# A change to a kernel

A Trainium2 kernel in Tile. Each change is traced through the code before it is run; then its result is given, and at the end why.

## The inputs

From the reference program:

~~~python
D_MODEL = 1024
BATCH = 1
SEQ = 256
DEPTH = 2
CHUNK = 64
Q_BLOCK = 128
SSD_HEADS = 8
SSD_HEAD_DIM = 64
SSD_WIDTH = SSD_HEADS * SSD_HEAD_DIM
SSD_GROUPS = 2
SSD_STATE = 128
SSD_CONV = 4
SSD_CHUNK = CHUNK
DIFF_HEADS = 4
DIFF_HEAD_DIM = 64
DIFF_V_DIM = 2 * DIFF_HEAD_DIM
DIFF_WIDTH = DIFF_HEADS * DIFF_V_DIM
ROT_DIM = DIFF_HEAD_DIM // 4
ROPE_THETA = 500000.0
MIX_WIDTH = SSD_WIDTH + DIFF_WIDTH
CONV_CH = SSD_WIDTH + 2 * SSD_GROUPS * SSD_STATE
QK_WIDTH = DIFF_HEADS * 2 * DIFF_HEAD_DIM
IN_SPLITS = (SSD_WIDTH, SSD_WIDTH + CONV_CH, SSD_WIDTH + CONV_CH + SSD_HEADS,
             SSD_WIDTH + CONV_CH + SSD_HEADS + QK_WIDTH,
             SSD_WIDTH + CONV_CH + SSD_HEADS + 2 * QK_WIDTH)
IN_COLS = SSD_WIDTH + CONV_CH + SSD_HEADS + 2 * QK_WIDTH + DIFF_WIDTH
D_FF = 2816
FFN_RES_WEIGHT = 0.5
DEEPNORM_ALPHA = (2 * DEPTH) ** 0.25
DEEPNORM_BETA = (8 * DEPTH) ** -0.25
N_SUB = 3
LN_EPS = 1e-5
~~~

The reference program's inputs, by name, type and shape:

~~~text
x: float32 [1, 256, 1024]
c: float32 [1, 1024]
positions: int32 [1, 256]
w_ada: float32 [2, 1024, 9216]
b_ada: float32 [2, 9216]
w_ffn_in: float32 [2, 2, 1024, 5632]
w_ffn_out: float32 [2, 2, 2816, 1024]
w_in: float32 [2, 1024, 3080]
conv_w: float32 [2, 4, 1024]
conv_b: float32 [2, 1024]
dt_bias: float32 [2, 8]
a_log: float32 [2, 8]
d_skip: float32 [2, 8]
ssd_norm_w: float32 [2, 512]
diff_lambda: float32 [2, 4, 64]
subln_w: float32 [2, 128]
w_out: float32 [2, 1024, 1024]
ln_g: float32 [2, 3, 1024]
ln_b: float32 [2, 3, 1024]
~~~

## The kernel

This version passes the check below. Parts that the changes do not touch are left out, as marked.

~~~python
import math
from contextlib import ExitStack
import numpy as np
import concourse.bass as bass
import concourse.tile as tile
from concourse import mybir
from concourse.masks import make_identity
from concourse._compat import with_exitstack
F32 = mybir.dt.float32
F32R = mybir.dt.float32r
I32 = mybir.dt.int32
AF = mybir.ActivationFunctionType
ALU = mybir.AluOpType
AX = mybir.AxisListType
PSUM = bass.MemoryType.PSUM
P = 128
D = 1024
KT = D // P
SEQ = 256
T = SEQ // P
DEPTH = 2
DFF = 2816
BC = 256
NB = DFF // BC
N_SUB = 3
ALPHA = (2 * DEPTH) ** 0.25
EPS = 1e-5
HEADS = 8
HD = 64
CHUNK = 64
ROPE_THETA = 500000.0
# ... lines 32 to 39 stand in the diff
    ctx: ExitStack,
    tc: tile.TileContext,
    x_in: bass.AP,
    c_in: bass.AP,
    positions: bass.AP,
    w_ada: bass.AP,
    b_ada: bass.AP,
# ... lines 47 to 61 left out
):
    nc = tc.nc
    V, S, G, PE = nc.vector, nc.scalar, nc.gpsimd, nc.tensor
    cp = ctx.enter_context(tc.tile_pool(name="cp", bufs=1))
    wp = ctx.enter_context(tc.tile_pool(name="wp", bufs=NW))
    rp = ctx.enter_context(tc.tile_pool(name="rp", bufs=NRAW))
    hp = ctx.enter_context(tc.tile_pool(name="hp", bufs=NDEF + LAG))
    tp = ctx.enter_context(tc.tile_pool(name="tp", bufs=2))
    sm = ctx.enter_context(tc.tile_pool(name="sm", bufs=3))
    pacc = ctx.enter_context(tc.tile_pool(name="pacc", bufs=2, space=PSUM))
    pgu = ctx.enter_context(tc.tile_pool(name="pgu", bufs=2, space=PSUM))
    pms = ctx.enter_context(tc.tile_pool(name="pms", bufs=2, space=PSUM))
    def wtile(shape, name, dt=F32):
        return wp.tile([P] + list(shape), dt, tag="w", name=name)
    def mps(name):
        return pms.tile([P, 512], F32, tag="ms", name=name)
    def gps(name):
        return pgu.tile([P, 512], F32, tag="gu", name=name)
    def aps(name):
        return pacc.tile([P, D], F32, tag="acc", name=name)
    def f(ap):
        return ap.bitcast(F32)
    def mm3(o, lh, ll, rh, rl, first, last):
        PE.matmul(o, lhsT=lh, rhs=rh, start=first, stop=False)
        PE.matmul(o, lhsT=lh, rhs=rl, start=False, stop=False)
        PE.matmul(o, lhsT=ll, rhs=rh, start=False, stop=last)
    def split(src, hi, lo):
        S.copy(hi, src)
        V.tensor_tensor(lo, src, f(hi), op=ALU.subtract)
    ident = cp.tile([P, P], F32, name="ident")
    make_identity(nc, ident)
    ones = cp.tile([P, P], F32, name="ones")
    G.memset(ones, 1.0)
    tri = cp.tile([P, P], F32, name="tri")
    G.affine_select(out=tri, in_=ones, compare_op=ALU.is_ge, fill=0.0, base=0,
                    pattern=[[1, P]], channel_multiplier=-1)
    gtm = cp.tile([P, P], F32, name="gtm")
    G.affine_select(out=gtm, in_=ones, compare_op=ALU.is_gt, fill=0.0, base=0,
                    pattern=[[-1, P]], channel_multiplier=1)
    neghalf = cp.tile([P, 16], F32, name="neghalf")
    G.memset(neghalf, -0.5)
    xs = cp.tile([P, T, D], F32, name="xs")
    uH = cp.tile([P, T, KT, P], F32R, name="uH")
    uL = cp.tile([P, T, KT, P], F32R, name="uL")
    def rstd(ms, n, name):
        r = sm.tile([P, 16], F32, tag="rs", name=name)
        G.tensor_tensor(r[:, :n], ms, neghalf[:, :n], op=ALU.pow)
        return r
    items = []
    pos = {"load": 0, "hi": 0, "lo": 0}
    raws, tiles, done = {}, {}, {}
    late = []
    def plan(kind, key, src):
        done[kind, key] = 2 * len(items) + 2
        items.append((kind, key, src))
    def issue_loads(upto):
        while pos["load"] < min(upto, len(items)):
            kind, key, src = items[pos["load"]]
            shape = [P, KT, BC] if kind == "cols" else [P, 2, D]
            raw = rp.tile(shape, F32, tag="raw", name=f"raw_{key}")
# ... lines 122 to 127 stand in the diff
        return raws[i][:, 4 * h:4 * h + 4, :] if kind == "cols" else raws[i][:, h, :]
    def hi_step():
# ... lines 130 to 136 stand in the diff
        hi = wtile(shape, f"h{key}_{h}", F32R)
        lo = wtile(shape, f"l{key}_{h}", F32R)
        tiles.setdefault((kind, key), []).append((hi, lo))
        S.copy(hi, raw_half(n))
        pos["hi"] += 1
        return True
    def hi(n):
        for _ in range(n):
            if pos["hi"] >= 2 * len(items) or pos["hi"] >= 2 * pos["load"] or not hi_step():
                return
    def step(n=1):
        for _ in range(n):
            k = pos["lo"]
            if k >= 2 * len(items):
                return
# ... lines 152 to 160 stand in the diff
                ht, lt = tiles[kind, key][h]
                V.tensor_tensor(lt, raw_half(k), f(ht), op=ALU.subtract)
            pos["lo"] += 1
            if h == 1:
                issue_loads(i + 1 + NRAW)
    def upto(kind, key):
        step(done[kind, key] - pos["lo"])
    def take(kind, key):
        upto(kind, key)
        return tiles.pop((kind, key))
    def flush():
        while late:
            late.pop(0)()
    cT = cp.tile([P, KT], F32, name="cT")
    bcol = []
    def setup_cond():
        crow = tp.tile([KT, P], F32, tag="row8", name="crow", bufs=1)
        nc.sync.dma_start(crow, c_in.rearrange("o (k p) -> (o k) p", p=P))
        brs = []
        for l in range(DEPTH):
            br = tp.tile([72, P], F32, tag=f"brow{l}", name=f"br{l}", bufs=1)
            brs.append(br)
            nc.sync.dma_start(br, b_ada[l].rearrange("(r p) -> r p", p=P))
        for t in range(T):
            nc.sync.dma_start(xs[:, t, :], x_in[0, t * P:(t + 1) * P, :])
        issue_loads(NRAW)
        pc = mps("pc")
        PE.transpose(pc[:, :KT], crow, ident[:KT, :KT])
        S.activation(cT, pc[:, :KT], AF.Silu)
        for l in range(DEPTH):
            pb = mps(f"pb{l}")
            PE.transpose(pb[:, :72], brs[l], ident[:72, :72])
            bt = cp.tile([P, 72], F32, name=f"bcol{l}")
# ... lines 194 to 201 stand in the diff
        return [(l, 3 * s + 2, q) for q in range(4)]
    def ada_step(key, raw, k):
        l, ch, q = key
        kt = 2 * q + k
        s, w = divmod(ch, 3)
        if kt == 0:
            adas[l, ch] = wtile([D], f"ada{l}_{ch}")
            if w == 2:
                G.memset(adas[l, ch], 0.0)
                nc.sync.dma_start(adas[l, ch][0:1, :], b_ada[l, ch * D:(ch + 1) * D].unsqueeze(0))
        acc = adas[l, ch]
        if kt == 0 and w < 2:
            V.tensor_scalar(acc, raw, cT[:, 0:1], None, op0=ALU.mult)
        else:
# ... lines 216 to 221 stand in the diff
            gr = wtile([D], f"gate{l}_{s}")
            gates[l, s] = gr
            half = 1.0 if s == 1 else 0.5
            for h in range(2):
                pp = mps(f"pg{l}_{s}_{h}")
# ... lines 227 to 320 stand in the diff
                fn()
        return gap
    H1 = lambda: hi(1)
    H2 = lambda: hi(2)
    ST = lambda: step(1)
    def form_a(o, t, w):
        for kt in range(KT):
            wh, wl = w[kt // 4]
            mm3(o, uH[:, t, kt, :], uL[:, t, kt, :], wh[:, kt % 4, :], wl[:, kt % 4, :], kt == 0, kt == KT - 1)
    def form_b(o, w, j):
        sl = slice(j * P, (j + 1) * P)
        for kt in range(KT):
            wh, wl = w[kt // 4]
            mm3(o, wh[:, kt % 4, sl], wl[:, kt % 4, sl], uH[:, :, kt, :], uL[:, :, kt, :], kt == 0, kt == KT - 1)
    class Ffn:
        def __init__(self, l, s, ada):
# ... lines 337 to 341 left out
            self.ada = list(ada)
        def plan_in(self, b):
            plan("cols", f"g{self.nm}_{b}", self.win[:, b * BC:(b + 1) * BC])
            plan("cols", f"u{self.nm}_{b}", self.win[:, DFF + b * BC:DFF + (b + 1) * BC])
        def plan_out(self, b):
            plan("rows", f"o{self.nm}_{b}", self.wout[b * BC:(b + 1) * BC, :])
        def plan(self):
            for b in range(NA):
                self.plan_in(b)
        def plan_rest(self):
            n = NB - NA - 1
            for b in range(NA, NB):
                self.plan_in(b)
                if b == NA:
                    for k in range(NA):
                        self.plan_out(k)
                else:
                    self.plan_out(b - 1)
                i = b - NA
                m = len(self.ada)
                lo_, hi_ = m * min(i, n) // n, m * min(i + 1, n) // n
                for a in self.ada[lo_:hi_]:
                    plan_ada(*a)
                self.mark = getattr(self, "mark", {})
                self.mark[b] = 2 * len(items)
            self.plan_out(NB - 1)
        def weights(self, b):
            return take("cols", f"g{self.nm}_{b}"), take("cols", f"u{self.nm}_{b}")
# ... lines 370 to 372 left out
        def evac(self, o, name):
            sg = tp.tile([P, BC], F32, tag="sg", name="sg" + name)
            S.activation(sg, o[:, 0:BC], AF.Silu)
# ... lines 376 to 378 left out
        def mm_a(self, t, b):
            if b not in self.wa:
                self.wa[b] = self.weights(b)
            o = gps(f"oa{self.nm}_{t}{b}")
# ... lines 383 to 385 left out
        def evac_a(self, t, b):
            self.oa[t, b] = self.evac(self.oa[t, b], f"a{self.nm}_{t}{b}")
        def turn_a(self, t, b):
            hf = self.oa.pop((t, b))
# ... lines 390 to 392 left out
            pt = mps(f"ph{self.nm}_{t}{b}")
            for j in range(2):
                PE.transpose(pt[:, j * P:(j + 1) * P], hf[:, j * P:(j + 1) * P], ident)
            ptv = pt[:, 0:BC].rearrange("p (j c) -> p j c", j=2)
            split(ptv, hH[:, :, t * P:(t + 1) * P], hL[:, :, t * P:(t + 1) * P])
        def start(self):
            for b in range(NA):
# ... lines 400 to 406 stand in the diff
                self.wos[b] = take("rows", f"o{self.nm}_{b}")
# ... lines 408 to 414 stand in the diff
        def out_both(self, b, j):
            self.out_mm(0, b, j)
            if b < NB - NDEF:
                self.out_mm(1, b, j)
        def rest(self, nxt):
            w0 = self.mark[NA]
            seq = [(1, b) for b in range(NA)]
            ev = [(0, b) for b in range(1, NA)] + seq
            prev = (0, 0)
            for i, (t, b) in enumerate(seq):
                self.mm_a(t, b)
                self.turn_a(*prev)
                self.evac_a(*ev[i])
                prev = ev[i]
                step((w0 - pos["lo"]) * (i + 1) // (len(seq) + 1))
                flush()
            for e in ev[len(seq):]:
                self.turn_a(*prev)
                self.evac_a(*e)
# ... lines 434 to 436 left out
            upto("rows", f"o{self.nm}_{0}")
# ... lines 438 to 440 left out
            rows = None
            for b in range(NA, NB):
                step(self.mark[b] - pos["lo"])
                w = self.weights(b)
                self.htile(b)
                if b == NB - 1:
                    rows = ln_rows(self.l, self.s)
                    target = done["rows", f"o{self.nm}_{b}"] + (4 if nxt else 0)
                else:
                    target = self.mark[b + 1]
                for j in range(2):
                    step((target - pos["lo"] + 1 - j) // (2 - j))
                    o = gps(f"ob{self.nm}_{b}{j}")
                    form_b(o[:, 0:BC], w[0], j)
                    form_b(o[:, BC:2 * BC], w[1], j)
                    self.out_both(b - 1, j)
                    hf = self.evac(o, f"b{self.nm}_{b}{j}")
# ... lines 458 to 468 stand in the diff
                return
            finish(self.l, self.s, 0, self.accs[0], rows, gaps({0: [H2], 1: [H1], 2: [ST], 3: [ST], 4: [ST], 5: [ST]}))
            nxt.start()
            finish(self.l, self.s, 1, self.accs[1], rows, gaps(nxt.gap1()))
    inv2pi = 1.0 / (2.0 * math.pi)
    cs_t = cp.tile([P, T, 2, 8], F32, name="cs_t")
    lam_t = cp.tile([P, DEPTH], F32, name="lam_t")
    nega = cp.tile([P, DEPTH * HEADS], F32, name="nega")
    dtb = cp.tile([P, DEPTH * HEADS], F32, name="dtb")
    dsk = cp.tile([P, DEPTH * HEADS], F32, name="dsk")
    def setup_mixer():
        inv = np.float32(ROPE_THETA) ** (-np.arange(8, dtype=np.float32) * np.float32(2.0) / np.float32(16))
        posi = sm.tile([P, T], I32, tag="posi", name="posi", bufs=1)
        for t in range(T):
            nc.sync.dma_start(posi[:, t:t + 1], positions[0:1, t * P:(t + 1) * P].rearrange("o p -> p o"))
        posf = sm.tile([P, T], F32, tag="posf", name="posf", bufs=1)
        V.tensor_copy(posf, posi)
        ang = sm.tile([P, T, 8], F32, tag="ang", name="ang", bufs=1)
        for j in range(8):
            V.tensor_scalar(ang[:, :, j], posf, float(inv[j]), None, op0=ALU.mult)
        MAGIC = 12582912.0
        kk = sm.tile([P, T, 8], F32, tag="kk", name="kk", bufs=1)
        V.tensor_scalar(kk, ang, inv2pi, None, op0=ALU.mult)
        V.tensor_scalar(kk, kk, MAGIC, None, op0=ALU.add)
        V.tensor_scalar(kk, kk, MAGIC, None, op0=ALU.subtract)
        c1 = 6.28125
        c2 = float(np.float32(np.float32((2 * math.pi - c1) * 2 ** 20).astype(np.int32)) / 2 ** 20)
        c3 = 2 * math.pi - c1 - c2
        for cc in (c1, c2, c3):
            V.scalar_tensor_tensor(ang, kk, -cc, ang, op0=ALU.mult, op1=ALU.add)
        V.tensor_scalar(ang, ang, 3.1415925, -3.1415925, op0=ALU.min, op1=ALU.max)
        S.activation(cs_t[:, :, 1, :], ang, AF.Sin)
        sh = sm.tile([P, T, 8], F32, tag="sh", name="sh", bufs=1)
        S.activation(sh, ang, AF.Sin, scale=0.5)
        V.tensor_tensor(sh, sh, sh, op=ALU.mult)
        V.tensor_scalar(cs_t[:, :, 0, :], sh, -2.0, 1.0, op0=ALU.mult, op1=ALU.add)
        nc.sync.dma_start(nega, a_log.rearrange("l h -> (l h)").partition_broadcast(P))
        nc.sync.dma_start(dtb, dt_bias.rearrange("l h -> (l h)").partition_broadcast(P))
        nc.sync.dma_start(dsk, d_skip.rearrange("l h -> (l h)").partition_broadcast(P))
        lt = wtile([DEPTH * 2, 2, 64], "dl")
        nc.sync.dma_start(lt.rearrange("p a b d -> p (a b d)"),
                          diff_lambda.rearrange("l r d -> (l r d)").partition_broadcast(P))
        S.activation(nega, nega, AF.Exp)
        V.tensor_scalar(nega, nega, -1.0, None, op0=ALU.mult)
        V.tensor_scalar(dsk, dsk, 0.5, None, op0=ALU.mult)
        V.tensor_tensor(lt[:, :, 0, :], lt[:, :, 0, :], lt[:, :, 1, :], op=ALU.mult)
        le = sm.tile([P, DEPTH * 2], F32, tag="le", name="le", bufs=1)
        V.tensor_reduce(le, lt[:, :, 0, :], axis=AX.X, op=ALU.add)
        S.activation(le, le, AF.Exp)
        for l in range(DEPTH):
            li = 0.8 - 0.6 * math.exp(-0.3 * l)
            V.tensor_tensor(lam_t[:, l:l + 1], le[:, 2 * l + 1:2 * l + 2], le[:, 2 * l:2 * l + 1], op=ALU.subtract)
# ... lines 521 to 527 stand in the diff
            self.qk = None
        def plan_cols(self, key, c0):
            plan("cols", key + self.nm, self.win[:, c0:c0 + BC])
        def plan(self):
# ... lines 532 to 543 stand in the diff
                plan("rows", f"w{q}{self.nm}", self.wo2d[q * 256:(q + 1) * 256, :])
        def proj(self, i, t):
            o = gps(f"oqk{self.nm}_{t}{i}")
            for j in range(2):
                k = 2 * i + j
                if k not in self.w:
                    self.w[k] = take("cols", f"qk{k}{self.nm}")
                form_a(o[:, j * BC:(j + 1) * BC], t, self.w[k])
            self.o[i, t] = o
        def evac(self, i, t):
            S.copy(self.qk[i][:, t, :], self.o.pop((i, t)))
        def start(self):
            self.qk = [wtile([T, 512], f"qk{self.nm}_{i}") for i in range(2)]
            for i in range(2):
                self.proj(i, 0)
        def gap1(self):
            return {1: [H1], 2: [lambda: self.evac(0, 0)], 3: [ST], 4: [ST]}
        def rest(self, nxt):
            mixer(self, nxt)
    def mixer(mx_, nxt):
        l, qk, nm = mx_.l, mx_.qk, mx_.nm
# ... lines 565 to 567 left out
        cvr = tp.tile([40, P], F32, tag="cvr", name="cvr" + nm, bufs=1)
        nc.sync.dma_start(cvr[0:32, :], conv_w[l].rearrange("i (c p) -> (i c) p", p=P))
        nc.sync.dma_start(cvr[32:40, :], conv_b[l].rearrange("(c p) -> c p", p=P))
        wdt = sm.tile([P, KT, HEADS], F32, tag="wdt", name="wdt" + nm, bufs=1)
        nc.sync.dma_start(wdt, win[:, DT0:DT0 + HEADS].rearrange("(k p) c -> p k c", p=P))
        snw = tp.tile([P, 512], F32, tag="snw", name="snw" + nm, bufs=1)
        nc.sync.dma_start(snw, ssd_norm_w[l].partition_broadcast(P))
        sbw = tp.tile([P, P], F32, tag="sbw", name="sbw" + nm, bufs=1)
        nc.sync.dma_start(sbw, subln_w[l].partition_broadcast(P))
        qkT = [wtile([4, SEQ], f"qkT{nm}_{i}") for i in range(2)]
        qT, kT = qkT
        def rope(i, t):
            qv = qk[i][:, t, :].rearrange("p (m d) -> p m d", m=8)
            tr = sm.tile([P, 4, 8, 8], F32, tag="rope", name=f"rope{nm}_{i}{t}", bufs=1)
            co = cs_t[:, t, 0, :].unsqueeze(1).broadcast_to([P, 8, 8])
            si = cs_t[:, t, 1, :].unsqueeze(1).broadcast_to([P, 8, 8])
# ... lines 584 to 590 left out
        def turn_qk(i, t):
            pt = mps(f"pqk{nm}_{i}{t}")
# ... lines 593 to 619 left out
        wdh = sm.tile([P, KT, HEADS], F32R, tag="wdh", name="wdh" + nm, bufs=1)
# ... lines 621 to 627 left out
        def sx(name):
            return sm.tile(bcs, F32, tag="sx", name=name + nm, bufs=6)
# ... lines 630 to 673 left out
        at = {}
        def scores_mm(t):
            nk = (t + 1) * P
            if t == 0:
                sc = aps(f"sc{nm}_0").rearrange("p (j h k) -> p j h k", j=2, h=4)
                scv = [sc[:, 0], sc[:, 1]]
            else:
                scv = [aps(f"sc{nm}_1{j}").rearrange("p (h k) -> p h k", h=4) for j in range(2)]
            at[t] = scv
            for j in range(2):
                for h in range(4):
                    PE.matmul(scv[j][:, h, :], lhsT=qT[64 * j:64 * j + 64, h, t * P:(t + 1) * P],
                              rhs=kT[64 * j:64 * j + 64, h, 0:nk], start=True, stop=True)
        def softmax(t):
            nk = (t + 1) * P
            scv = at[t]
            pr = [wtile([4, nk], f"pr{nm}_{t}{j}") for j in range(2)]
            mx = sm.tile([P, 8], F32, tag="mx", name=f"mx{nm}_{t}", bufs=2)
            ssum = sm.tile([P, 8], F32, tag="ss", name=f"ss{nm}_{t}", bufs=2)
            for j in range(2):
                V.memset(scv[j][0:CHUNK, :, nk - CHUNK:nk], -1e30)
                V.tensor_reduce(mx[:, 4 * j:4 * j + 4], scv[j], axis=AX.X, op=ALU.max)
                V.tensor_scalar(mx[:, 4 * j:4 * j + 4], mx[:, 4 * j:4 * j + 4], -0.125, None, op0=ALU.mult)
                for h in range(4):
                    S.activation(pr[j][:, h, :], scv[j][:, h, :], AF.Exp, bias=mx[:, 4 * j + h:4 * j + h + 1],
                                 scale=0.125, accum_out=ssum[:, 4 * j + h:4 * j + h + 1])
            at[t] = pr, ssum
# ... lines 701 to 709 left out
        def turn_a(t):
            aT = wtile([T, 4, P], f"aT{nm}_{t}")
            for kt in range(t + 1):
                pt = mps(f"paT{nm}_{t}{kt}")
# ... lines 714 to 717 left out
        def av(t, vt):
# ... lines 719 to 724 left out
            sq = wtile([512], f"sqo{nm}_{t}")
# ... lines 726 to 745 left out
        def gram():
            g_ = wtile([2, 3, P], "gm" + nm)
            for g in range(2):
                Bt, Ct = xcb[:, g, :], xcb[:, 2 + g, :]
                pg = mps(f"pgm{nm}_{g}")
# ... lines 751 to 758 left out
        def turn_x(t):
            pt = mps(f"pxs{nm}_{t}")
# ... lines 761 to 784 left out
        def carry():
# ... lines 786 to 793 left out
            V.tensor_tensor(xk[:, 1, :], xk[:, 1, :], yo, op=ALU.add)
        yvt = []
        def y_mm(t):
            mt = ssd.pop(t)
            pd = mps(f"pd{nm}_{t}")
            for h in range(HEADS):
                PE.matmul(pd[:, h * HD:(h + 1) * HD], lhsT=mt[:, h, :], rhs=xd[:, t, h * HD:(h + 1) * HD],
                          start=True, stop=True)
            if not yvt:
                yvt.append(wtile([T, 512], "yv" + nm))
            V.tensor_tensor(yvt[0][:, t, :], pd, xk[:, t, :], op=ALU.add)
        def gate_z(t):
            o = zv.pop(("z", t))
            yv = yvt[0][:, t, :]
            zt = wtile([512], f"zt{nm}_{t}")
            S.activation(zt, o, AF.Tanh, scale=0.5)
            V.scalar_tensor_tensor(zt, zt, 1.0, o, op0=ALU.add, op1=ALU.mult)
            V.tensor_tensor(yv, yv, zt, op=ALU.mult)
            sy = sm.tile([P, 2], F32, tag="sy", name=f"sy{nm}_{t}")
            for g in range(2):
                gs = slice(g * 256, (g + 1) * 256)
                S.activation(zt[:, gs], yv[:, gs], AF.Square, accum_out=sy[:, g:g + 1])
            V.tensor_scalar(sy, sy, 0.25 / 256.0, EPS, op0=ALU.mult, op1=ALU.add)
            r = rstd(sy, 2, f"ry{nm}_{t}")
            y = yc(t, 0)
            for g in range(2):
                gs = slice(g * 256, (g + 1) * 256)
                V.scalar_tensor_tensor(y[:, gs], yv[:, gs], r[:, g:g + 1], snw[:, gs], op0=ALU.mult, op1=ALU.mult)
        def to_feature(t, half):
            y = yc(t, half)
            pt = mps(f"py{nm}_{t}{half}")
            for k in range(4):
                PE.transpose(pt[:, k * P:(k + 1) * P], y[:, k * P:(k + 1) * P], ident)
            split(pt.rearrange("p (k c) -> p k c", k=4), uH[:, t, 4 * half:4 * half + 4, :],
                  uL[:, t, 4 * half:4 * half + 4, :])
        wo = {}
        accs = {}
        def proj(t, half):
            if t not in accs:
                accs[t] = aps(f"acc{nm}_{t}")
            for k in range(4 * half, 4 * half + 4):
                if k // 2 not in wo:
                    wo[k // 2] = take("rows", f"w{k // 2}{nm}")
                wh, wl = wo[k // 2][k % 2]
                for h in range(2):
                    cs = slice(h * 512, (h + 1) * 512)
                    mm3(accs[t][:, cs], uH[:, t, k, :], uL[:, t, k, :], wh[:, cs], wl[:, cs],
                        half == 1 and k == 4, half == 0 and k == 3)
        mx_.proj(0, 1)
        pcv = mps("pcv" + nm)
        PE.transpose(pcv[:, :40], cvr, ident[:40, :40])
        V.tensor_copy(cv.rearrange("p a b -> p (a b)"), pcv[:, :40])
        V.tensor_scalar(snw, snw, 0.5, None, op0=ALU.mult)
        V.tensor_scalar(sbw, sbw, 1.0 - lam_init, None, op0=ALU.mult)
        split(wdt, wdh, wdl)
        rope(0, 0)
        mx_.evac(1, 0)
        turn_qk(0, 0)
        step(2)
        rope(1, 0)
        mx_.proj(1, 1)
        mx_.w = {}
        turn_qk(1, 0)
        mx_.evac(0, 1)
        rope(0, 1)
        step(2)
        dtp = dt_mm()
        mx_.evac(1, 1)
        rope(1, 1)
        xbc_mm(2)
        turn_qk(0, 1)
        turn_qk(1, 1)
        dt_finish(*dtp)
        step(2)
        xbc_evac(2)
        scores_mm(0)
        xbc_mm(3)
        softmax(0)
        step(2)
        xbc_evac(3)
        scores_mm(1)
        xbc_mm(0)
        cums()
        softmax(1)
        step(2)
        xbc_evac(0)
        gm = gram()
        xbc_mm(1)
        seg_pre(0)
        combine(0)
        step(2)
        xbc_evac(1)
        turn_a(0)
        seg(0)
        tok_mm("v", 0)
        vt = wtile([T, 512], "vt" + nm)
        seg_pre(1)
        seg_mul(0)
        combine(1)
        S.copy(vt[:, 0, :], zv.pop(("v", 0)))
        turn_x(0)
        turn_x(1)
        step(2)
        seg(1)
        y_mm(0)
        tok_mm("v", 1)
        seg_mul(1)
        turn_a(1)
        S.copy(vt[:, 1, :], zv.pop(("v", 1)))
        av(0, vt)
        carry()
        step(2)
        y_mm(1)
        upto("cols", f"z0{nm}")
        tok_mm("z", 0)
        flush()
        av(1, vt)
        gate_z(0)
        to_feature(0, 1)
        step(2)
        tok_mm("z", 1)
        to_feature(1, 1)
        upto("rows", f"w3{nm}")
        gate_z(1)
        proj(0, 1)
        to_feature(0, 0)
        rows = ln_rows(l, s)
        proj(0, 0)
        to_feature(1, 0)
        proj(1, 1)
        proj(1, 0)
        step(4)
# ... lines 926 to 957 stand in the diff
def kernel(**inputs):
    import numpy as _np
    import concourse.bacc as _bacc
    import concourse.tile as _tile
    from concourse import mybir as _mybir
    from concourse.bass_utils import run_bass_kernel_spmd as _run
    nc = _bacc.Bacc("TRN2", target_bir_lowering=False, num_devices=1)
    arrays, args = {}, []
    for name in _INS:
        a = _np.ascontiguousarray(inputs[name])
        arrays[f"in_{name}_dram"] = a
        args.append(nc.dram_tensor(f"in_{name}_dram", a.shape, _mybir.dt.from_np(a.dtype), kind="ExternalInput").ap())
    for i, (shape, dtype) in enumerate(_OUTS):
        dt = _mybir.dt.from_np(_np.dtype(dtype))
        args.append(nc.dram_tensor(f"out_{i}_dram", shape, dt, kind="ExternalOutput").ap())
# ... lines 973 to 977 left out
~~~

## The check

Each version is built for the chip and then run in the instruction-level simulator with its race detector on. The run must end, and the outputs must be finite and agree with the reference within bounds. A version can fail by a data race, a semaphore race, a deadlock, NaN or inf, wrong values, a read of memory that it has not written, or a refusal by the build. The simulator fills memory that was never written with NaN and refuses most reads of bytes that still belong to an earlier tile. Tile gives a tile its slot at its first write; tiles of one tag take their slots in the order in which the code first writes them, while other ready work may be reordered; a deadlock over slots is found when the kernel is built. The race detector takes semaphore waits and drains, with what follows from them, as order. Queue order serves between TensorE's matmuls and transposes, except in the row-tile case below; on another engine it does not order a compute instruction's write after an earlier compute instruction's read, whatever the distance. It also counts as data races, when nothing orders them, two engines on one PSUM bank and 32-partition quadrant, reads included; two matmuls from different row tiles of one tiling mode into one bank and quadrant; and two Pool instructions in which different Q7 cores both read or both write the same 16 partitions, the cores being counted from each operand's start partition. A wait on an engine's compute instruction covers its earlier compute instructions. Most reads of SBUF or PSUM bytes last written under another tensor's name are refused, padding included.

## Change 1, to the kernel above

~~~diff
--- before.py
+++ after.py
@@ -32,8 +32,8 @@
 Z0, X0, DT0, Q0, K0, V0 = 0, 512, 1536, 1544, 2056, 2568
 NA = 2
 NDEF = 3
-NW = 31
-NRAW = 3
+NW = 26
+NRAW = 4
 LAG = 1
 @with_exitstack
 def kernel_body(
@@ -122,6 +122,13 @@
             nc.sync.dma_start(raw, src.rearrange("(k p) c -> p k c", p=P))
             raws[pos["load"]] = raw
             pos["load"] += 1
+    sel = []
+    for h in range(2):
+        sl = cp.tile([P, P], F32, name=f"sel{h}")
+        G.memset(sl, 0.0)
+        G.memset(sl[32 * h:32 * h + 2, :], 1.0)
+        G.memset(sl[64 + 32 * h:65 + 32 * h, :], 1.0)
+        sel.append(sl)
     def raw_half(n):
         i, h = divmod(n, 2)
         kind = items[i][0]
@@ -130,7 +137,7 @@
         n = pos["hi"]
         i, h = divmod(n, 2)
         kind, key, _ = items[i]
-        if kind == "ada":
+        if kind in ("ada", "adp"):
             return False
         issue_loads(i + 1)
         shape = [4, BC] if kind == "cols" else [D]
@@ -152,9 +159,9 @@
             i, h = divmod(k, 2)
             kind, key, _ = items[i]
             issue_loads(i + 1)
-            if kind == "ada":
+            if kind in ("ada", "adp"):
                 pos["hi"] = max(pos["hi"], k + 1)
-                ada_step(key, raw_half(k), h)
+                (ada_step if kind == "ada" else adp_step)(key, raw_half(k), h)
             else:
                 if pos["hi"] <= k:
                     hi_step()
@@ -194,8 +201,8 @@
             V.tensor_copy(bt, pb[:, :72])
             bcol.append(bt)
     mods, gates, adas = {}, {}, {}
-    def plan_ada(l, ch, q):
-        plan("ada", (l, ch, q), w_ada[l, q * 256:(q + 1) * 256, ch * D:(ch + 1) * D])
+    def plan_ada(l, ch, q, pe=False):
+        plan("adp" if pe else "ada", (l, ch, q), w_ada[l, q * 256:(q + 1) * 256, ch * D:(ch + 1) * D])
     def plan_mod(l, s):
         return [(l, 3 * s + w, q) for w in range(2) for q in range(4)]
     def plan_gate(l, s):
@@ -216,6 +223,56 @@
             V.scalar_tensor_tensor(acc, raw, cT[:, kt:kt + 1], acc, op0=ALU.mult, op1=ALU.add)
         if kt == KT - 1:
             late.append(lambda: ada_post(l, s, w, adas.pop((l, ch))))
+    adp = {"free": None}
+    def adp_step(key, raw, k):
+        l, ch, q = key
+        kt = 2 * q + k
+        s, w = divmod(ch, 3)
+        if kt == 0:
+            if adp["free"] is None:
+                two = aps(f"adp{l}_{ch}")
+                adp[l, ch], adp["free"] = two[:, 0:512], two[:, 512:1024]
+            else:
+                adp[l, ch], adp["free"] = adp["free"], None
+            V.memset(adp[l, ch], 0.0)
+        pa = adp[l, ch]
+        for h in range(2):
+            j = 32 * (2 * k + h)
+            PE.matmul(pa[j:j + 1, :], lhsT=cT[:, kt:kt + 1], rhs=raw[:, h * 512:(h + 1) * 512],
+                      start=(q == 0), stop=(q == 3), tile_position=(0, j))
+        if kt == KT - 1:
+            late.append(lambda: adp_post(l, s, w, adp.pop((l, ch))))
+    def adp_post(l, s, w, pa):
+        ch = 3 * s + w
+        cpy = wtile([512], f"adc{l}_{ch}")
+        S.copy(cpy, pa)
+        if w == 2:
+            gr = wtile([D], f"gate{l}_{s}")
+            gates[l, s] = gr
+            half = 1.0 if s == 1 else 0.5
+            for h in range(2):
+                c0 = ch * D + h * 512
+                nc.sync.dma_start(cpy[32 * h + 1:32 * h + 2, :], b_ada[l, c0:c0 + 512].unsqueeze(0))
+            for h in range(2):
+                pp = mps(f"pg{l}_{s}_{h}")
+                PE.matmul(pp, lhsT=sel[h], rhs=cpy, start=True, stop=True)
+                V.tensor_scalar(gr[:, h * 512:(h + 1) * 512], pp, 1.0, half, op0=ALU.add, op1=ALU.mult)
+            return
+        pp = mps(f"pm{l}_{ch}")
+        for k in range(KT):
+            PE.matmul(pp[:, k:k + 1], lhsT=cpy[:, (k % 4) * P:(k % 4 + 1) * P], rhs=sel[k // 4][:, 0:1],
+                      start=True, stop=True)
+        mod_cols(l, s, w, pp)
+    def mod_cols(l, s, w, pp):
+        ch = 3 * s + w
+        if w == 0:
+            mods[l, s] = sm.tile([P, 2, KT], F32, tag="mod", name=f"mod{l}_{s}", bufs=3)
+        md = mods[l, s]
+        bc = bcol[l][:, ch * KT:(ch + 1) * KT]
+        if w == 0:
+            V.tensor_tensor(md[:, 0, :], pp[:, :KT], bc, op=ALU.add)
+        else:
+            V.scalar_tensor_tensor(md[:, 1, :], pp[:, :KT], 1.0, bc, op0=ALU.add, op1=ALU.add)
     def ada_post(l, s, w, acc):
         ch = 3 * s + w
         if w == 2:
@@ -227,94 +284,109 @@
                 PE.matmul(pp, lhsT=ones, rhs=acc[:, h * 512:(h + 1) * 512], start=True, stop=True)
                 V.tensor_scalar(gr[:, h * 512:(h + 1) * 512], pp, 1.0, half, op0=ALU.add, op1=ALU.mult)
             return
-        if w == 0:
-            mods[l, s] = sm.tile([P, 2, KT], F32, tag="mod", name=f"mod{l}_{s}", bufs=3)
-        md = mods[l, s]
         pp = mps(f"pm{l}_{ch}")
         for k in range(KT):
             PE.matmul(pp[:, k:k + 1], lhsT=acc[:, k * P:(k + 1) * P], rhs=ones[:, 0:1], start=True, stop=True)
-        bc = bcol[l][:, ch * KT:(ch + 1) * KT]
-        if w == 0:
-            V.tensor_tensor(md[:, 0, :], pp[:, :KT], bc, op=ALU.add)
-        else:
-            V.scalar_tensor_tensor(md[:, 1, :], pp[:, :KT], 1.0, bc, op0=ALU.add, op1=ALU.add)
+        mod_cols(l, s, w, pp)
+    HALF = (slice(0, 512), slice(512, 1024))
+    def add2(a2, name):
+        nm_ = sm.tile([P, 1], F32, tag="nm", name="nm" + name)
+        V.tensor_scalar(nm_, a2[:, 0:1], a2[:, 1:2], -1.0 / D, op0=ALU.add, op1=ALU.mult)
+        return nm_
+    def sum_sq(src, nmean, junk, name):
+        ss = sm.tile([P, 2], F32, tag="css", name="ss" + name)
+        for h in range(2):
+            S.activation(junk[:, HALF[h]], src[:, HALF[h]], AF.Square, bias=nmean, accum_out=ss[:, h:h + 1])
+        return ss
     def rstd_of(ss, name):
-        ve = sm.tile([P, 1], F32, tag="ve", name="ve" + name)
-        V.tensor_scalar(ve, ss, 1.0 / D, EPS, op0=ALU.mult, op1=ALU.add)
-        return rstd(ve, 1, "r" + name)
-    def neg_mean(sm_, name):
-        nm_ = sm.tile([P, 1], F32, tag="nm", name="nm" + name)
-        V.tensor_scalar(nm_, sm_, -1.0 / D, None, op0=ALU.mult)
-        return nm_
-    def centred_sq(src, nmean, junk, name):
-        ss = sm.tile([P, 1], F32, tag="css", name="ss" + name)
-        S.activation(junk, src, AF.Square, bias=nmean, accum_out=ss)
-        return ss
-    def modulate(l, s, t, nmean, junk, gap):
-        md = mods[l, s]
+        ve = sm.tile([P, 2], F32, tag="ve", name="ve" + name)
+        V.tensor_scalar(ve[:, 0:1], ss[:, 0:1], ss[:, 1:2], 1.0 / D, op0=ALU.add, op1=ALU.mult)
+        V.tensor_scalar(ve[:, 1:2], ve[:, 0:1], EPS, None, op0=ALU.add)
+        return rstd(ve[:, 1:2], 1, "r" + name)
+    def standardise(l, s, t, nmean, ss, gap, turn):
         nm = f"m{l}_{s}_{t}"
-        ss = centred_sq(xs[:, t, :], nmean, junk, nm)
-        gap(2)
         r = rstd_of(ss, nm)
         gap(3)
         xn = wtile([D], "xn" + nm)
         pts = []
         for h in range(2):
-            hs = slice(512 * h, 512 * (h + 1))
-            V.tensor_scalar(xn[:, hs], xs[:, t, hs], nmean[:, 0:1], r[:, 0:1], op0=ALU.add, op1=ALU.mult)
-            pt = mps(f"pt{nm}_{h}")
+            V.tensor_scalar(xn[:, HALF[h]], xs[:, t, HALF[h]], nmean[:, 0:1], r[:, 0:1], op0=ALU.add, op1=ALU.mult)
+            pt = turn(h)
             pts.append(pt)
             for k in range(4):
                 kk = 4 * h + k
                 PE.transpose(pt[:, k * P:(k + 1) * P], xn[:, kk * P:(kk + 1) * P], ident)
         gap(4)
+        return pts
+    def modulate(l, s, t, pts, gap):
+        md = mods[l, s]
+        nm = f"m{l}_{s}_{t}"
         for h in range(2):
             u = tp.tile([P, 4, P], F32, tag="u", name=f"u{nm}_{h}")
             for k in range(4):
                 kk = 4 * h + k
-                S.activation(u[:, k, :], pts[h][:, k * P:(k + 1) * P], AF.Identity,
-                             bias=md[:, 0, kk:kk + 1], scale=md[:, 1, kk:kk + 1])
+                src = pts[h][:, k * P:(k + 1) * P]
+                if k < 2:
+                    S.activation(u[:, k, :], src, AF.Identity, bias=md[:, 0, kk:kk + 1], scale=md[:, 1, kk:kk + 1])
+                else:
+                    V.tensor_scalar(u[:, k, :], src, md[:, 1, kk:kk + 1], md[:, 0, kk:kk + 1],
+                                    op0=ALU.mult, op1=ALU.add)
             split(u, uH[:, t, 4 * h:4 * h + 4, :], uL[:, t, 4 * h:4 * h + 4, :])
             gap(5 + h)
-    def modulate_first(t, gap):
+    def first_stats(t):
         nm = f"i{t}"
-        s1 = sm.tile([P, 1], F32, tag="s1", name="s1" + nm)
-        V.tensor_reduce(s1, xs[:, t, :], axis=AX.X, op=ALU.add)
-        nmean = neg_mean(s1, nm)
-        modulate(0, 0, t, nmean, aps("jk" + nm), gap)
+        s1 = sm.tile([P, 2], F32, tag="s1", name="s1" + nm)
+        for h in range(2):
+            V.tensor_reduce(s1[:, h:h + 1], xs[:, t, HALF[h]], axis=AX.X, op=ALU.add)
+        nmean = add2(s1, nm)
+        two = aps("pt" + nm)
+        ss = sum_sq(xs[:, t, :], nmean, two, nm)
+        return standardise(0, 0, t, nmean, ss, gaps({}), lambda h: two[:, HALF[h]])
     def ln_rows(l, s):
         lg = wtile([D], f"lg{l}_{s}")
         nc.sync.dma_start(lg, ln_g[l, s].partition_broadcast(P))
         lb = wtile([D], f"lb{l}_{s}")
         nc.sync.dma_start(lb, ln_b[l, s].partition_broadcast(P))
-        return lg, lb
+        slb = sm.tile([P, 1], F32, tag="slb", name=f"slb{l}_{s}", bufs=2)
+        S.activation(lb, lb, AF.Identity, accum_out=slb)
+        return lg, lb, slb
     def next_sub(l, s):
         if s < N_SUB - 1:
             return l, s + 1
         return (l + 1, 0) if l < DEPTH - 1 else None
     def finish(l, s, t, acc, rows, gap):
-        lg, lb = rows
+        lg, lb, slb = rows
         nm = f"p{l}_{s}_{t}"
         fg = wtile([D], "fg" + nm)
         gap(0)
-        V.tensor_tensor(fg, acc, gates[l, s], op=ALU.mult)
-        s1 = sm.tile([P, 1], F32, tag="s1", name="s1" + nm)
-        V.scalar_tensor_tensor(fg, xs[:, t, :], ALPHA, fg, op0=ALU.mult, op1=ALU.add, accum_out=s1)
-        nmean = neg_mean(s1, nm)
-        ss = centred_sq(fg, nmean, acc, nm)
-        V.scalar_tensor_tensor(fg, fg, nmean[:, 0:1], lg, op0=ALU.add, op1=ALU.mult)
+        s1 = sm.tile([P, 2], F32, tag="s1", name="s1" + nm)
+        for h in range(2):
+            hs = HALF[h]
+            V.tensor_tensor(fg[:, hs], acc[:, hs], gates[l, s][:, hs], op=ALU.mult)
+            V.scalar_tensor_tensor(fg[:, hs], xs[:, t, hs], ALPHA, fg[:, hs], op0=ALU.mult, op1=ALU.add,
+                                   accum_out=s1[:, h:h + 1])
+        nmean = add2(s1, nm)
+        ss = sum_sq(fg, nmean, acc, nm)
+        sq = sm.tile([P, 1], F32, tag="sq1", name="sq" + nm)
+        V.scalar_tensor_tensor(fg, fg, nmean[:, 0:1], lg, op0=ALU.add, op1=ALU.mult, accum_out=sq)
         r = rstd_of(ss, nm)
         gap(1)
         nx = next_sub(l, s)
         if nx is None:
-            for h in range(2):
-                hs = slice(512 * h, 512 * (h + 1))
+            for hs in HALF:
                 V.scalar_tensor_tensor(xs[:, t, hs], fg[:, hs], r[:, 0:1], lb[:, hs], op0=ALU.mult, op1=ALU.add)
                 nc.sync.dma_start(out[0, t * P:(t + 1) * P, hs], xs[:, t, hs])
             return
-        s2 = sm.tile([P, 1], F32, tag="s2", name="s2" + nm)
-        V.scalar_tensor_tensor(xs[:, t, :], fg, r[:, 0:1], lb, op0=ALU.mult, op1=ALU.add, accum_out=s2)
-        modulate(nx[0], nx[1], t, neg_mean(s2, "q" + nm), acc, gap)
+        n2 = sm.tile([P, 2], F32, tag="n2", name="n2" + nm)
+        V.tensor_scalar(n2[:, 0:1], sq, r[:, 0:1], slb[:, 0:1], op0=ALU.mult, op1=ALU.add)
+        V.tensor_scalar(n2[:, 1:2], n2[:, 0:1], -1.0 / D, None, op0=ALU.mult)
+        for hs in HALF:
+            V.scalar_tensor_tensor(xs[:, t, hs], fg[:, hs], r[:, 0:1], lb[:, hs], op0=ALU.mult, op1=ALU.add)
+        nmean = n2[:, 1:2]
+        ss = sum_sq(xs[:, t, :], nmean, acc, "q" + nm)
+        gap(2)
+        pts = standardise(nx[0], nx[1], t, nmean, ss, gap, lambda h: mps(f"pt{nm}_{h}"))
+        modulate(nx[0], nx[1], t, pts, gap)
     def gaps(table):
         def gap(i):
             for fn in table.get(i, ()):
@@ -400,7 +472,7 @@
                 self.mm_a(0, b)
         def gap1(self):
             return {1: [H1], 2: [lambda: self.evac_a(0, 0)], 3: [ST], 4: [ST]}
-        def out_mm(self, t, b, j):
+        def out_mm(self, t, b, j, halves=(0, 1)):
             if self.accs[t] is None:
                 self.accs[t] = aps(f"acc{self.nm}_{t}")
             if b not in self.wos:
@@ -408,7 +480,7 @@
             hH, hL = self.hts[b]
             wh, wl = self.wos[b][j]
             tk = slice(t * P, (t + 1) * P)
-            for h in range(2):
+            for h in halves:
                 cs = slice(h * 512, (h + 1) * 512)
                 mm3(self.accs[t][:, cs], hH[:, j, tk], hL[:, j, tk], wh[:, cs], wl[:, cs],
                     b == 0 and j == 0, b == NB - 1 and j == 1)
@@ -458,11 +530,13 @@
                     hH, hL = self.hts[b]
                     split(hf, hH[:, j, :], hL[:, j, :])
                     flush()
-            for j in range(2):
-                self.out_mm(0, NB - 1, j)
-            for b in range(NB - NDEF, NB):
+            for h in range(2):
                 for j in range(2):
-                    self.out_mm(1, b, j)
+                    self.out_mm(0, NB - 1, j, (h,))
+            for h in range(2):
+                for b in range(NB - NDEF, NB):
+                    for j in range(2):
+                        self.out_mm(1, b, j, (h,))
             if nxt is None:
                 for t in range(T):
                     finish(self.l, self.s, t, self.accs[t], rows, gaps({}))
@@ -521,7 +595,7 @@
             V.tensor_scalar(lam_t[:, l:l + 1], lam_t[:, l:l + 1], li, None, op0=ALU.subtract)
     class Mixer:
         def __init__(self, l, ada):
-            self.l, self.ada = l, list(ada)
+            self.l, self.ada = l, ada
             self.win, self.wo2d = w_in[l], w_out[l]
             self.nm = f"x{l}"
             self.w, self.o = {}, {}
@@ -532,12 +606,15 @@
             for i, c0 in enumerate((Q0, Q0 + BC, K0, K0 + BC)):
                 self.plan_cols(f"qk{i}", c0)
         def plan_rest(self):
-            for b in (2, 3, 0, 1):
+            early, ada = self.ada
+            for n, b in enumerate((2, 3, 0, 1)):
                 self.plan_cols(f"c{b}", X0 + b * BC)
+                for a in early[2 * n:2 * n + 2]:
+                    plan_ada(*a, pe=True)
             for i in range(2):
                 self.plan_cols(f"v{i}", V0 + i * BC)
-            for a in self.ada:
-                plan_ada(*a)
+            for a in ada:
+                plan_ada(*a, pe=True)
             for i in range(2):
                 self.plan_cols(f"z{i}", Z0 + i * BC)
             for q in (2, 3, 0, 1):
@@ -926,32 +1003,29 @@
         finish(l, s, 0, accs[0], rows, gaps({0: [H2], 1: [H1], 2: [ST], 3: [ST], 4: [ST], 5: [ST]}))
         nxt.start()
         finish(l, s, 1, accs[1], rows, gaps(nxt.gap1()))
-    if True:
-        subs = []
-        for l in range(DEPTH):
-            m = [plan_mod(l, s) for s in range(N_SUB)]
-            g = [plan_gate(l, s) for s in range(N_SUB)]
-            if l + 1 < DEPTH:
-                after = plan_mod(l + 1, 0) + plan_gate(l + 1, 0)
-            else:
-                after = []
-            first = m[1] + g[0] + m[2] if l == 0 else m[1] + m[2]
-            subs += [Ffn(l, 0, first), Mixer(l, g[1]), Ffn(l, 2, g[2] + after)]
-        for a in plan_mod(0, 0):
-            plan_ada(*a)
-        n0 = 2 * len(items)
-        for sub in subs:
-            sub.plan()
-            sub.plan_rest()
-        setup_cond()
-        step(n0)
-        flush()
-        setup_mixer()
-        modulate_first(0, gaps({3: [H1]}))
-        subs[0].start()
-        modulate_first(1, gaps(subs[0].gap1()))
-        for i, sub in enumerate(subs):
-            sub.rest(subs[i + 1] if i + 1 < len(subs) else None)
+    subs = []
+    for l in range(DEPTH):
+        m = [plan_mod(l, s) for s in range(N_SUB)]
+        g = [plan_gate(l, s) for s in range(N_SUB)]
+        after = plan_mod(l + 1, 0) if l + 1 < DEPTH else []
+        subs += [Ffn(l, 0, m[1] + g[0]), Mixer(l, (m[2], g[1])), Ffn(l, 2, g[2] + after)]
+    for a in plan_mod(0, 0):
+        plan_ada(*a, pe=True)
+    n0 = 2 * len(items)
+    for sub in subs:
+        sub.plan()
+        sub.plan_rest()
+    setup_cond()
+    pts = [first_stats(t) for t in range(T)]
+    step(n0)
+    flush()
+    setup_mixer()
+    hi(2)
+    modulate(0, 0, 0, pts[0], gaps({}))
+    subs[0].start()
+    modulate(0, 0, 1, pts[1], gaps({5: [lambda: subs[0].evac_a(0, 0)]}))
+    for i, sub in enumerate(subs):
+        sub.rest(subs[i + 1] if i + 1 < len(subs) else None)
 _INS = ['x', 'c', 'positions', 'w_ada', 'b_ada', 'w_ffn_in', 'w_ffn_out', 'w_in', 'conv_w', 'conv_b',
         'dt_bias', 'a_log', 'd_skip', 'ssd_norm_w', 'diff_lambda', 'subln_w', 'w_out', 'ln_g', 'ln_b']
 _OUTS = [((1, 256, 1024), 'float32')]
~~~

### Trace

1. The diff, hunk by hunk.
   - `NW` 31 to 26 and `NRAW` 3 to 4: slots of tags "w" and "raw".
   - `sel`: two [128,128] tiles in `cp`, each with three Pool memsets.
   - `hi_step` and `step` accept kind "adp"; `plan_ada` gains `pe`.
   - `adp_step`, `adp_post`, `mod_cols`: for the chunks planned with `pe=True`, the adaLN product moves to TensorE. One `aps` tile (tag "acc") is shared by two chunks.
   - The LayerNorm helpers work in halves. `first_stats` replaces `modulate_first` and returns PSUM views; `modulate` takes `pts`.
   - `out_mm` gains `halves`, and the closing output loops are reordered.
   - `Mixer.ada` becomes a pair; `plan_rest` spreads `early`.
   - The start order becomes `first_stats` for both t, `step(n0)`, `flush`, `setup_mixer`, `modulate`.

2. Space. The "w" tag loses 5 slots of 4 KiB (a [D] fp32 row), the "raw" tag gains one of 8 KiB, and `sel` adds 1 KiB. The sum falls, so SBUF is not a concern.

3. Does `sel` match the rows that `adp_step` writes? The row is `j = 32 * (2 * k + h)`. With k=0 this gives 0 and 32 for h=0 and 1; with k=1 it gives 64 and 96. So half h lives in rows 32h and 64+32h. `sel[h]` holds ones in rows 32h, 32h+1 and 64+32h. Row 32h+1 is the bias row filled by `nc.sync.dma_start(cpy[32 * h + 1:32 * h + 2, :], ...)` for w == 2, and it is zero from `V.memset(adp[l, ch], 0.0)` for w < 2. For h=0 the rows are 0, 1, 64; for h=1 they are 32, 33, 96. The algebra agrees.

4. Does accumulation hold within the shared bank? Each chunk has 512 fp32 columns, exactly one bank, and each of its four row groups sits in its own quadrant. `start=(q == 0)` is set for k=0 at rows 0 and 32 and for k=1 at rows 64 and 96, each the first matmul of its quadrant. The Trainium skill's PSUM page says that `first_mm` clears bits, not data, over the bank and the written quadrants, so the other rows keep the memset zeros. The matmuls with q=1..3 add to their own row, and `stop=(q == 3)` ends it. The row tile is 0 throughout (K=128), so only column tiles differ.

5. Operands. `lhsT=cT[:, kt:kt+1]` is [128,1], the moving side is [128,512] fp32, and the output starts at 0, 32, 64 or 96 with a matching `tile_position`. `raw_half` for kind "adp" takes the else branch, `raws[i][:, h, :]`, a [128,1024] row from a raw tile of shape `[P, 2, D]`. These are legal.

6. Who holds the "acc" slots at startup? The pool line is unchanged: `pacc = ... tc.tile_pool(name="pacc", bufs=2, space=PSUM)`, and `aps` always uses tag "acc". The pool cannot be larger: two tiles of two banks, plus two "gu" banks and two "ms" banks, make all 8.
   - In PSUM, `setup_cond` allocates only `mps` tiles in the printed lines.
   - `first_stats(0)`: `two = aps("pt" + nm)` gives pti0. It is first written by `sum_sq(xs[:, t, :], nmean, two, nm)`, and then the transposes write `two[:, HALF[h]]`. Slot 1 is taken.
   - `first_stats(1)`: pti1 likewise takes slot 2.
   - Both lists of views are returned, to be read later.

7. Next in code order is `step(n0)`. The items planned first are `plan_mod(0, 0)` with `pe=True`: chunks 0 and 1, q = 0..3, so 8 items and n0 = 16 steps. On trip k=0 the key is (0, 0, 0) and kt = 0; `adp["free"]` is None, so `two = aps("adp0_0")` runs. This is a third tile of tag "acc", first written by `V.memset(adp[l, ch], 0.0)`. That write needs the slot of pti0 or pti1. At the ninth step, chunk 1 takes the free half, so only one extra tile is involved, but one is enough.

8. What releases pti0? Its last readers are in `modulate(0, 0, 0, pts[0], ...)`: `S.activation(u[:, k, :], src, AF.Identity, bias=md[:, 0, kk:kk + 1], scale=md[:, 1, kk:kk + 1])` and the `V.tensor_scalar` twin for k of 2 and 3. These read `md = mods[0, 0]`. That tile is written in `mod_cols` from `pp`, `pp` by matmuls from `cpy`, and `cpy` by `S.copy(cpy, pa)`, where `pa` is the adp0_0 view. All of that follows the memset of step 7.

9. Could pti1 go first? Its readers are `modulate(0, 0, 1, pts[1], ...)`, which use the same `mods[0, 0]`. Neither holder can be released before the modulation columns exist, and those need the third tile. Could the scheduler write adp0_0 before the pti tiles? Tiles of one tag are first written in code order, and the code calls `first_stats` for both t before `step(n0)`. So the cycle runs: memset of adp0_0, then a slot of tag "acc", then the modulate reads, then `md`, then adp0_0. It does not depend on timing. The old `modulate_first` ran after `step(n0)`, and its ada sums were in `wtile`, so no such cycle existed there.

10. Remaining places, briefly.
    - `early[2n:2n+2]` for n = 0..3 covers the 8 entries of m[2].
    - `out_mm` by halves keeps `b == 0 and j == 0` for the start; the closing flag comes at b = NB-1, j = 1, last within each half.
    - `n2` is written before it is read. `slb` is written by an accumulating activation; its sum with `r*sq` is the row sum of xs, as intended.
    - In each `sel` tile the full Pool memset overlaps each of the two small ones in partitions; the starts are 0, 32h and 64+32h. Order between them would have to come from a wait. Tile tracks write-after-write accesses, but whether it puts a wait here is not settled by the printed lines; any such fault appears only at run time.
    - Mixer's "acc" use (adp, scores, accs) stays in code order; left-out lines hide part of it.

11. Weighing. The slot cycle of steps 6 to 9 rests wholly on printed lines, holds on every schedule and is met while the build allocates slots, before any simulation. The Pool memsets rank second, being only possible and later. No illegal operand was found that would refuse the build sooner. The forecast is a deadlock over the two "acc" slots, reported when the kernel is built.

Verdict before the run: it deadlocks (chance of passing: 3 in 100).

### Result

The version deadlocked.

~~~text
DeadlockException: Deadlock detected!
Tile adp0_0_189 (needed by I-190, InstMemset from kernel.py::237) is waiting for a slot of tag 'acc' of pool 'pacc' (bufs=2); all of that tag's slots are held by pti0_144, pti1_169.
Tile raw_(0, 1, 0)_195 (needed by I-196, InstDMACopy from kernel.py::122) is waiting for a slot of tag 'raw' of pool 'rp' (bufs=4); all of that tag's slots are held by raw_(0, 0, 0)_120, raw_(0, 0, 1)_122, raw_(0, 0, 2)_124, raw_(0, 0, 3)_126.
Tile cvrx1_8223 (needed by I-8224, InstDMACopy from kernel.py::646) is waiting for a slot of tag 'cvr' of pool 'tp' (bufs=1); all of that tag's slots are held by cvrx0_2530.
Tile snwx1_8228 (needed by I-8229, InstDMACopy from kernel.py::651) is waiting for a slot of tag 'snw' of pool 'tp' (bufs=1); all of that tag's slots are held by snwx0_2535.
Tile sbwx1_8230 (needed by I-8231, InstDMACopy from kernel.py::653) is waiting for a slot of tag 'sbw' of pool 'tp' (bufs=1); all of that tag's slots are held by sbwx0_2537.
Tile wdhx1_8237 (needed by I-8299, InstTensorCopy from kernel.py::89) is waiting for a slot of tag 'wdh' of pool 'sm' (bufs=1); all of that tag's slots are held by wdhx0_2544.
If the tiles on a line above must be live at the same time, raise bufs= for their tag or give some of them another tag.
  line 1047, in kernel: with _tile.TileContext(nc) as tc:
~~~

## Trying a fix

Steps 6 to 9 found it: I-190 is their memset, and pti0_144 and pti1_169 hold both acc slots. The raw line follows. Chunks 0 and 1 need tag gu, idle then. Same slip: chunk 5's unused half would hold acc until layer 1, so only w == 0 should offer one.

~~~diff
--- before.py
+++ after.py
@@ -230,7 +230,9 @@
         s, w = divmod(ch, 3)
         if kt == 0:
-            if adp["free"] is None:
+            if (l, s) == (0, 0):
+                adp[l, ch] = gps(f"adp{l}_{ch}")
+            elif adp["free"] is None:
                 two = aps(f"adp{l}_{ch}")
-                adp[l, ch], adp["free"] = two[:, 0:512], two[:, 512:1024]
+                adp[l, ch], adp["free"] = two[:, 0:512], two[:, 512:1024] if w == 0 else None
             else:
                 adp[l, ch], adp["free"] = adp["free"], None
~~~

Two one-bank gu tiles hold chunks 0 and 1 and are freed by the copies in flush(), before subs[0].start() needs gu; both pti tiles keep acc. No PSUM is added. Gate tiles now end at their own flush. Remaining risks are hidden until now: 26 w slots in left-out mixer lines, and a Pool race among the sel memsets, whose operands start at different partitions. Together they leave the outcome open. Chance of passing: 66 in 100.

The patched version passed the check.

The pass confirms that the startup cycle is gone; the patched version was not run on a chip. The patch cures the fault, keeps the early statistics and gives up only the shared "acc" tile for chunks 0 and 1 and the use of a gate tile's second half by a later chunk. "need tag gu" is too strong: running `first_stats` after `flush()` would also break the cycle, at the cost of that early start. The `w == 0` condition was not tested alone.

## Why change 1 failed

The rule comes from the check's text and the code: a tag has bufs slots, its tiles are first written in code order, and a slot is free only after its holder's last use. Before the change, `modulate_first` ran after `step(n0)` and the sums of `ada_step` lay in `wtile` slots, so no "acc" tile waited on modulation columns that needed another "acc" tile.

On a chip. The build stops while the instructions are being ordered, so no program exists and nothing reaches a chip.

The trace in hindsight. The forecast was right, and steps 6 to 9 decided it; they hold.

Step 10 left the Mixer's "acc" use at "stays in code order" and missed the half that the layer 0 gate's chunk 5 leaves in `adp["free"]`. The layer 1 Mixer's `early` takes it next, so one "acc" slot would stay held across the two Ffns between, each of which wants two for `accs`. No run showed this cycle by itself; the patched version closes it by offering the second half only for w == 0.

The doubt over the `sel` memsets is settled for the simulator alone: the patched version keeps them and passed.

To carry over. When a change keeps tiles or their views alive across later code, in PSUM or SBUF, count the tag's live tiles against bufs at each new first write, and check whether releasing the holders depends on the waiting tile.
